# A change to a kernel

A Trainium2 kernel in raw Bass for eight cores. Each change is traced through the code before it is run; then its result is given, and at the end why.

## The inputs

From the reference program:

~~~python
D_MODEL = 1024
BATCH = 8
SEQ = 2048
DEPTH = 2
DEC_BATCH = 128
DEC_SEQ = 1
GM_HEADS = 4
GM_HEAD_DIM = D_MODEL // 8
GM_WIDTH = GM_HEADS * GM_HEAD_DIM
GM_CHUNK = 128
ML_HEADS = 4
ML_HEAD_DIM = D_MODEL // 8
ML_WIDTH = ML_HEADS * ML_HEAD_DIM
ML_CONV = 4
ML_CHUNK = 64
D_MIX = GM_WIDTH + ML_WIDTH
N_IN = 2 * GM_WIDTH + 2 * ML_WIDTH + 2 * ML_HEADS
MEM_TOKENS = 256
XA_HEADS = 4
XA_HEAD_DIM = D_MODEL // XA_HEADS
D_FF = 4 * D_MODEL
EPS = 1e-6
NEG = -1e30
def setup_inputs(seed: int = 0) -> dict:
    key = jax.random.key(seed)
    ks = iter(jax.random.split(key, 48))
    f32 = jnp.float32
    nrm = lambda shape, s: s * jax.random.normal(next(ks), shape, f32)
    gain = lambda shape: 1.0 + nrm(shape, 0.02)
    H, Dh = ML_HEADS, ML_HEAD_DIM
    return {
        "x_prompt": nrm((BATCH, SEQ, D_MODEL), 1.0),
        "x_sample": nrm((DEC_BATCH, DEC_SEQ, D_MODEL), 1.0),
        "mem_prompt": nrm((BATCH, MEM_TOKENS, D_MODEL), 1.0),
        "cache_mem_k": nrm((DEPTH, DEC_BATCH, MEM_TOKENS, XA_HEADS, XA_HEAD_DIM), 1.0),
        "cache_mem_v": nrm((DEPTH, DEC_BATCH, MEM_TOKENS, XA_HEADS, XA_HEAD_DIM), 1.0),
        "state_C": nrm((DEPTH, DEC_BATCH, H, Dh, Dh), 0.1),
        "state_n": nrm((DEPTH, DEC_BATCH, H, Dh), 0.1),
        "state_m": 2.0 + nrm((DEPTH, DEC_BATCH, H), 0.5),
        "state_conv": nrm((DEPTH, DEC_BATCH, ML_CONV - 1, ML_WIDTH), 1.0),
        "norm_mix_g": gain((DEPTH, D_MODEL)),
        "w_in": nrm((DEPTH, D_MODEL, N_IN), D_MODEL ** -0.5),
        "gm_v_norm_g": gain((DEPTH, GM_WIDTH)),
        "gm_ws": nrm((DEPTH, GM_HEADS, GM_CHUNK, GM_CHUNK), GM_CHUNK ** -0.5),
        "gm_bs": 1.0 + nrm((DEPTH, GM_HEADS, GM_CHUNK), 0.1),
        "ml_conv_w": nrm((DEPTH, ML_CONV, ML_WIDTH), 0.5),
        "ml_conv_b": nrm((DEPTH, ML_WIDTH), 0.01),
        "ml_wq": nrm((DEPTH, H, Dh, Dh), Dh ** -0.5),
        "ml_wk": nrm((DEPTH, H, Dh, Dh), Dh ** -0.5),
        "ml_wv": nrm((DEPTH, H, Dh, Dh), Dh ** -0.5),
        "ml_b_i": nrm((DEPTH, H), 0.1),
        "ml_b_f": jnp.linspace(3.0, 6.0, H, dtype=f32)[None, :] + nrm((DEPTH, H), 0.1),
        "ml_out_norm_g": gain((DEPTH, ML_WIDTH)),
        "ml_skip": 1.0 + nrm((DEPTH, ML_WIDTH), 0.1),
        "w_out": nrm((DEPTH, D_MIX, D_MODEL), D_MIX ** -0.5),
        "norm_mem_g": gain((DEPTH, D_MODEL)),
        "w_ck": nrm((DEPTH, D_MODEL, D_MODEL), D_MODEL ** -0.5),
        "w_cv": nrm((DEPTH, D_MODEL, D_MODEL), D_MODEL ** -0.5),
        "norm_xa_g": gain((DEPTH, D_MODEL)),
        "w_cq": nrm((DEPTH, D_MODEL, D_MODEL), D_MODEL ** -0.5),
        "w_co": nrm((DEPTH, D_MODEL, D_MODEL), D_MODEL ** -0.5),
        "norm_ffn_g": gain((DEPTH, D_MODEL)),
        "w_up": nrm((DEPTH, D_MODEL, D_FF), D_MODEL ** -0.5),
        "w_down": nrm((DEPTH, D_FF, D_MODEL), D_FF ** -0.5),
        "norm_f_g": gain((D_MODEL,)),
    }
~~~

## The kernel

This version passes the check below. Parts that the changes do not touch are left out, as marked.

~~~python
import math
from contextlib import ExitStack
import numpy as np
import concourse.bass as bass
import concourse.mybir as mybir
from concourse.bass_utils import run_bass_kernel_spmd
F32 = mybir.dt.float32
BF16 = mybir.dt.bfloat16
AF = mybir.ActivationFunctionType
ALU = mybir.AluOpType
AX = mybir.AxisListType
NCORES = 8
DEPTH = 2
# ... lines 14 to 23 left out
GT = 2
# ... lines 25 to 27 left out
IN_SPECS = [
# ... lines 29 to 39 left out
    ("norm_ffn_g", [DEPTH, D]), ("w_up", [DEPTH, D, DFF]), ("w_down", [DEPTH, DFF, D]),
# ... lines 41 to 72 left out
class Steps:
# ... lines 74 to 80 left out
    def inc(self, ins, l, name):
        self.done += 1
        assert self.done == self.at(l, name), name
        ins.then_inc(self.sem, 1)
def v4(ap, n=128):
    return ap.rearrange("p (h x) -> p h x", h=4)
def bc4(ap, r, n=128):
    return ap.unsqueeze(2).to_broadcast([r, 4, n])
def build_nc():
    nc = bass.Bass("TRN2", target_bir_lowering=False)
    I = {n: nc.dram_tensor(n, s, F32, kind="ExternalInput").ap() for n, s in IN_SPECS}
    O = {n: nc.dram_tensor(n, s, F32, kind="ExternalOutput").ap() for n, s in OUT_SPECS}
    with ExitStack() as top:
        def sem(name):
            return top.enter_context(nc.semaphore(name))
        base = 16640
        end = 229344
        place = [base]
        def sb(name, shape, dt, where=place):
            nbytes = int(np.prod(shape[1:])) * mybir.dt.size(dt)
            t = nc.alloc_sbuf_tensor_at(name, shape, dt, offset=where[0])
            where[0] += (nbytes + 31) // 32 * 32
            assert where[0] <= end, (name, where[0])
            return t
        xP = sb("xP", [128, NT, D], F32)
        xS = sb("xS", [NS, D], F32)
        identf = sb("identf", [128, 128], F32)
        identb = sb("identb", [128, 128], BF16)
        maskst = sb("maskst", [128, 128], F32)
        onesf = sb("onesf", [128, 128], F32)
        onesb = sb("onesb", [1, 128], BF16)
        selb = sb("selb", [128, 16, 16], F32)
        gbc = sb("gbc", [128, D], F32)
        hn = sb("hn", [128, 2, D], BF16)
        nst = sb("nst", [128, 8, 2], F32)
# ... lines 116 to 122 stand in the diff
        wv = sb("wv", [128, 4, 128], BF16, pl)
        kvo_at = [pl[0]]
        gvbc = sb("gvbc", [128, 512], F32, pl)
        pcol = sb("pcol", [128, 28], F32, pl)
        bif = sb("bif", [4, 4], F32, pl)
# ... lines 128 to 134 stand in the diff
        hT = sb("hT", [128, 3, 8, GW], BF16, pl)
        uT_at = pl[0]
        uT = sb("uT", [128, 4, GW], BF16, pl)
        vtok = sb("vtok", [128, GT, 512], BF16, pl)
        vg = sb("vg", [128, 2, 512], F32, pl)
        cacc_at = pl[0]
        cacc = sb("cacc", [128, 4, GW], F32, pl)
        kvo_at.append(pl[0])
        tht = sb("tht", [128, 4, GW], BF16, pl)
        xmb_at = pl[0]
        xmb = sb("xmb", [128, 4, GW], BF16, pl)
        par_at = []
        caT, sigo, qT, kT, Ktok = [], [], [], [], []
        for p in range(2):
            par_at.append(pl[0])
            caT.append(sb("caT%d" % p, [128, 4, GW], BF16, pl))
            sigo.append(sb("sigo%d" % p, [128, 4, GW], BF16, pl))
            qT.append(sb("qT%d" % p, [128, 4, GW], BF16, pl))
            kT.append(sb("kT%d" % p, [128, 4, GW], BF16, pl))
            Ktok.append(sb("Ktok%d" % p, [128, GT, 512], BF16, pl))
# ... lines 155 to 160 stand in the diff
        ST = sb("ST", [128, 4, 128], BF16, pl)
        mend = sb("mend", [3, 512], F32, [hct_at])
        nend = sb("nend", [4, 128], F32, [hct_at + 2048])
        Cst = sb("Cst", [128, 2, 2, 129], F32, pl)
        Cbf = sb("Cbf", [128, 2, 2, 129], BF16, pl)
        Em = sb("E", [128, 2, 4, 8], F32, pl)
        small = sb("small", [128, 2, 8, 2, 2], F32, pl)
        vst = sb("vst", [128, GT, 2], F32, pl)
        emf = sb("emf", [128, 2, 2], F32, pl)
        nflat = sb("nflat", [128, 2, 2], F32, pl)
        Gd = sb("Gd", [4, 4, GT], F32, pl)
        mc = sb("mc", [4, 1], F32, pl)
# ... lines 173 to 180 stand in the diff
        hTs = sb("hTs", [128, 8, 32], BF16, pl)
        uvs = sb("uvs", [128, 2, 128], F32, pl)
        xms = sb("xms", [128, 128], F32, pl)
        os_ = sb("os", [128, 128], F32, pl)
        zg = sb("zg", [128, 2], F32, pl)
        gs = sb("gs", [128, 24], F32, pl)
        zj = sb("zj", [128, 128], F32, pl)
        assert pl[0] <= uT_at
        pl = [uT_at]
        memt = sb("memt", [128, 2, D], F32, pl)
        assert pl[0] <= cacc_at
        pl = [cacc_at]
        rb = sb("rb", [128, 8, 128], F32, pl)
        assert pl[0] <= xmb_at
        pl = [xmb_at]
        cs = sb("cs", [128, 3, 128], F32, pl)
        n0 = sb("n0", [128, 128], F32, pl)
        assert pl[0] <= par_at[0]
        mnT = sb("mnT", [128, 8, MEM], BF16, [hT_at])
        pl = [keep]
        Wck = sb("Wck", [128, 8, D], BF16, pl)
        Wcv = sb("Wcv", [128, 8, D], BF16, pl)
        assert pl[0] <= hT_at
        C0a = sb("C0a", [128, 2, 2, 4, 128], F32, [par_at[0]])
        kvo = [sb("kvo%d" % i, [128, 512], F32, [a]) for i, a in enumerate(kvo_at)]
        C0b = sb("C0b", [128, 2, 2, 4, 128], F32, [uT_at])
        C0t = [C0a[:, 0], C0a[:, 1], C0b[:, 0], C0b[:, 1]]
        qmask = sb("qmask", [128, 4, R, R], F32, [hT_at + 8 * GW * 2])
        pl = [par_at[0] + 8192]
        mask32 = sb("mask32", [128, 32], F32, pl)
        hsum = sb("hsum", [128, 128], F32, pl)
        m0 = sb("m0", [128, 1], F32, pl)
        par = sb("par", [128, 5], F32, pl)
        prod = sb("prod", [128, 4, 128], F32, pl)
        s1 = sb("s1", [128, 128], F32, pl)
        th = sb("th", [128, 128], F32, pl)
        ca0 = sb("ca0", [128, 128], F32, pl)
        cask = sb("cask", [128, 128], F32, pl)
        cxb = sb("cxb", [128, 2, 128], BF16, pl)
        cxT = sb("cxT", [128, 2, 128], BF16, pl)
        qvk = sb("qvk", [128, 3, 128], F32, pl)
        wv_s = sb("wv_s", [128, 128], F32, pl)
        kk = sb("kk", [128, 128], F32, pl)
        vn = sb("vn", [128, 128], F32, pl)
        dg = sb("dg", [128, 128], F32, pl)
        decbc = sb("decbc", [128, 128], F32, pl)
        wvm = sb("wvm", [128, 4, 128], F32, pl)
# ... lines 228 to 239 stand in the diff
        sqf = sb("sqf", [128, 2, D], BF16, [mvT_at])
        mkT = sb("mkT", [128, 8, MEM], BF16, [hT_at])
# ... lines 242 to 248 stand in the diff
        pT = sb("pT", [128, 2, R, 4], F32, pl)
        att_s = sb("att_s", [128, 256], BF16, pl)
        attTs = sb("attTs", [128, 8, R], BF16, pl)
# ... lines 252 to 258 stand in the diff
        qb = sb("qb", [128, 2, D], F32, pl)
        Pm = sb("Pm", [128, 2, 4, R, R], F32, pq)
        Pun = sb("Pun", [128, 2, 2, MEM], F32, pl)
        Pn = sb("Pn", [128, 2, 4, MEM], BF16, pl)
        PTs = sb("PTs", [128, 2, 8, 128], BF16, pl)
        hq_s = sb("hq_s", [R, D], F32, pl)
        scT = sb("scT", [128, 2, R, 4], F32, pl)
        nsta_at = pl[0]
        nsta = sb("nsta", [128, 33, 2], F32, pl)
        assert pl[0] <= early_at
        hqd = nc.dram_tensor("hqd", [DEPTH, R, D], F32, kind="Internal").ap()
        pl = [arena]
# ... lines 271 to 280 stand in the diff
        PSB = PS[:, 3:5, :].rearrange("p a (b x) -> p a b x", b=2)
        PSC = PS[:, 5:7, :].rearrange("p a (b x) -> p a b x", b=2)
        PH = PS[:, 3, :].bitcast(BF16).rearrange("p (a h x) -> p a h x", a=2, h=4)[:, 0]
        s_bar = sem("stage_end")
        s_const = sem("constants_set")
        s_constv = sem("identb_set")
        s_x = [sem("x_loaded%d" % i) for i in range(NG)]
        s_xs = sem("xs_loaded")
        s_gbc = sem("gain_loaded")
        s_ss = sem("norm_sumsq")
        s_r0 = sem("norm_mean")
        s_rs = sem("norm_rstd")
        s_hn = sem("norm_scaled")
        s_hnT = sem("norm_transposed")
        s_hT = sem("norm_copied_out")
        s_win = {c: sem("win_loaded_%s" % c) for c in "gxuvo"}
        s_wsm = sem("wqkv_loaded")
        s_wout = sem("wout_loaded")
        s_mixc = sem("mixer_rows_loaded")
        s_prep = sem("mixer_prep_pe")
        s_prepv = sem("mixer_prep_dve")
        s_prepp = sem("mixer_prep_pool")
        s_rfull = sem("ring_filled")
        s_rf = [sem("ring_emptied%d" % i) for i in range(2)]
        s_vss = sem("v_sumsq")
        s_vr0 = sem("v_mean")
        s_vrs = sem("v_rstd")
        s_vtok = sem("v_normed")
        s_halo = sem("conv_halo_kept")
        s_xmb = sem("xm_bf16")
        s_sk = sem("skip_scaled")
        s_cv = sem("conv_tap")
        s_th = sem("conv_tanh")
# ... lines 314 to 384 left out
        s_ffull = sem("ffn_ring_filled")
        s_ff = [sem("ffn_ring_emptied%d" % i) for i in range(6)]
        s_aT = sem("ffn_squared")
        s_yo = sem("y_scaled")
        s_yst = [sem("y_stored%d" % i) for i in range(2)]
        N_MIX, N_MIXS, N_MEM, N_ATTS, N_ATT, N_FFN, N_PER = 0, 16, 17, 19, 20, 36, 53
# ... lines 391 to 397 left out
        for it in range(18):
            if it + 4 < 16:
                SQ.append(it + 4)
            if it >= 3:
                SQ.append(16 + it - 3)
# ... lines 403 to 423 left out
        def pool_rstd(e, n, rows):
            ns = nslot(n, rows)
            e.wait_ge(s_ss, sq_at(n) + 1)
            e.tensor_scalar(out=ns[:, 1:2], in0=ns[:, 0:1], scalar1=1.0 / D, scalar2=EPS,
                            op0=ALU.mult, op1=ALU.add).then_inc(s_r0, 1)
            e.wait_ge(s_r0, sq_at(n) + 1)
            e.tensor_tensor(out=ns[:, 1:2], in0=ns[:, 1:2], in1=mhalf[0:rows, 0:1],
                            op=ALU.pow).then_inc(s_rs, 1)
# ... lines 432 to 465 left out
        def pe_mixN(e, l, g, j, halves=(0, 1)):
            pe_transpose(e, l * N_PER + N_MIX + GT * g + j, 128, halves)
        def pe_mixA(e, l, g):
# ... lines 469 to 477 left out
            e.wait_ge(s_hT, 2 * (l * N_PER + N_MIX + GT * g + GT))
# ... lines 479 to 507 left out
            for c in range(2):
# ... lines 509 to 517 left out
                if g + 1 < NG:
                    pe_mixN(e, l, g + 1, 0, (c,))
# ... lines 520 to 526 left out
            for c in range(2):
# ... lines 528 to 542 left out
                if g + 1 < NG:
                    pe_mixN(e, l, g + 1, 1, (c,))
# ... lines 545 to 650 left out
        def act_mixN(e, l, g, j, halves=(0, 1)):
            n = l * N_PER + N_MIX + GT * g + j
            act_copy_out(e, n, hT[:, g % 3, :, j * 128:(j + 1) * 128], 128, halves)
        def act_mixsq(e, l, g, j):
            if l == 0:
                e.wait_ge(s_x[g], 16)
            act_sumsq(e, l * N_PER + N_MIX + GT * g + j, xP[:, GT * g + j, :], 128)
        def act_mixA(e, l, g):
# ... lines 659 to 684 left out
            for c in range(2):
# ... lines 686 to 688 left out
                if g + 1 < NG:
                    act_mixsq(e, l, g + 1, c)
# ... lines 691 to 772 left out
        def dve_prep(e, l):
            e.wait_ge(s_gbc, 16 * (4 * l + 1))
# ... lines 775 to 780 left out
        def dve_mixN(e, l, g, j):
            dve_scale(e, l * N_PER + N_MIX + GT * g + j, xP[:, GT * g + j, :], 128)
        def dve_mixA(e, l, g):
# ... lines 784 to 819 left out
            for j in range(GT):
                if g + 1 < NG:
                    dve_mixN(e, l, g + 1, j)
# ... lines 823 to 914 left out
                e.scalar_tensor_tensor(out=hT[:, g % 3, 4:8, sl], in0=sigo[p][:, :, sl], scalar=1.0, in1=hT[:, g % 3, 4:8, sl],
                                       op0=ALU.add, op1=ALU.mult).then_inc(s_y, 1)
                yield
            for j in range(GT):
                for hf in range(2):
                    e.wait_ge(s_op, 4 * G + 2 * j + hf + 1)
                    xv = xP[:, GT * g + j, hf * 512:(hf + 1) * 512]
                    e.tensor_tensor(out=xv, in0=PS[:, 5 + hf, :], in1=xv, op=ALU.add).then_inc(s_xa, 1)
                    yield
        def dve_mix_end(e, l):
            e.wait_ge(s_cst, NT * (l + 1))
            e.tensor_tensor(out=Gd[:, :, 0], in0=G3[:, GW - 1:GW].to_broadcast([4, 4]), in1=identf[0:4, 0:4],
                            op=ALU.mult).then_inc(s_mendv, 1)
            e.wait_ge(s_mends, 3 * l + 2)
            e.tensor_tensor(out=Ctmp[:], in0=Cst[:], in1=emf[:].unsqueeze(3).to_broadcast([128, 2, 2, 129]),
                            op=ALU.mult).then_inc(s_mendv, 1)
            e.wait_ge(s_mendv, 3 * l + 2)
            e.tensor_copy(out=nflat[:], in_=Ctmp[:, :, :, 128]).then_inc(s_mendv, 1)
        def pool_const(e):
            e.memset(identf[:], 0.0).then_inc(s_const, 1)
            e.wait_ge(s_const, 1)
            e.affine_select(out=identf[:], in_=identf[:], pattern=[[-1, 128]], compare_op=ALU.not_equal, fill=1.0, base=0,
                            channel_multiplier=1).then_inc(s_const, 1)
            e.memset(onesf[:], 1.0).then_inc(s_const, 1)
            e.memset(onesb[:], 1.0).then_inc(s_const, 1)
            e.wait_ge(s_const, 3)
            e.affine_select(out=maskst[:], in_=onesf[:], pattern=[[1, 128]], compare_op=ALU.is_ge, fill=0.0, base=0,
                            channel_multiplier=-1).then_inc(s_const, 1)
            e.affine_select(out=selb[:], in_=onesf[:, 0:16].unsqueeze(1).to_broadcast([128, 16, 16]),
                            pattern=[[1, 16], [-1, 16]], compare_op=ALU.is_equal, fill=0.0, base=0,
                            channel_multiplier=0).then_inc(s_const, 1)
            e.memset(mhalf[:], -0.5).then_inc(s_const, 1)
            e.affine_select(out=sel4[:].rearrange("p (a b) -> p a b", a=4), in_=onesf[0:4, :].rearrange("p (a b) -> p a b", a=4),
# ... lines 948 to 954 stand in the diff
            win("g", 2048, 2056)
            win("x", 1024, 1536)
            win("u", 0, 512)
            win("v", 512, 1024)
            win("o", 1536, 2048)
            e.dma_start(out=wq[:], in_=I["ml_wq"][l].rearrange("h d e -> d h e")).then_inc(s_wsm, 16)
            e.dma_start(out=wk[:], in_=I["ml_wk"][l].rearrange("h d e -> d h e")).then_inc(s_wsm, 16)
            e.dma_start(out=wv[:], in_=I["ml_wv"][l].rearrange("h d e -> d h e")).then_inc(s_wsm, 16)
            e.dma_start(out=bsr[:], in_=I["gm_bs"][l].rearrange("(o h) t -> o h t", o=1)).then_inc(s_wsm, 16)
            e.dma_start(out=Wout[:], in_=I["w_out"][l].rearrange("(k p) n -> p k n", p=128)).then_inc(s_wout, 16)
# ... lines 965 to 970 stand in the diff
            G = l * NG + g
            if g == NG - 1:
                e.wait_ge(s_op, 4 * (G - 1))
                SPOOL.inc(e.memset(hTs[:], 0.0), l, "hz")
            if g == 0:
                e.memset(xmT[:, :, 0:3], 0.0).then_inc(s_halo, 1)
            else:
                e.wait_ge(s_cv, 12 * G)
                e.tensor_copy(out=xmT[:, :, 0:3], in_=xmT[:, :, GW:GW + 3]).then_inc(s_halo, 1)
            yield
            yield
            yield
            b, k, _ = ring(G, RX + 1)
            e.wait_ge(s_rf[b], k + 1)
            e.tensor_copy(out=xmb[:, :, :], in_=xmT[:, :, 3:GW + 3]).then_inc(s_xmb, 1)
            yield
            for j in range(GT):
                if g + 1 < NG:
                    pool_rstd(e, l * N_PER + N_MIX + GT * (g + 1) + j, 128)
                elif j == 0:
                    pool_rstd(e, l * N_PER + N_MIXS, R)
                yield
            for j in range(GT):
                e.wait_ge(s_vss, GT * G + j + 1)
                e.tensor_scalar(out=vst[:, j, 1:2], in0=vst[:, j, 0:1], scalar1=1.0 / 512, scalar2=EPS, op0=ALU.mult,
                                op1=ALU.add).then_inc(s_vr0, 1)
                e.wait_ge(s_vr0, GT * G + j + 1)
                e.tensor_tensor(out=vst[:, j, 1:2], in0=vst[:, j, 1:2], in1=mhalf[:, 0:1], op=ALU.pow).then_inc(s_vrs, 1)
                yield
            for r in range(6):
                if g == NG - 1 and r == 3:
                    pool_ckv(e, l)
# ... lines 1003 to 1031 left out
        def sp_rows(e, l):
            def row(out, in_, **kw):
                e.dma_start(out=out, in_=in_, **kw).then_inc(s_mixc, 16)
            row(pstage[0:16, :], I["ml_conv_w"][l].rearrange("j (c p) -> (j c) p", p=128))
            row(pstage[16:20, :], I["ml_conv_b"][l].rearrange("(c p) -> c p", p=128))
            row(pstage[20:24, :], I["ml_skip"][l].rearrange("(c p) -> c p", p=128))
            row(pstage[24:28, :], I["ml_out_norm_g"][l].rearrange("(c p) -> c p", p=128))
            row(wsm[:], I["gm_ws"][l].rearrange("h t s -> t h s"))
            row(bif[:, 0:1], I["ml_b_i"][l].rearrange("(p o) -> p o", o=1))
            row(bif[:, 1:2], I["ml_b_f"][l].rearrange("(p o) -> p o", o=1))
            row(bif[:, 2:3], I["gm_ws"][l][:, 0, 0:1], allow_slow_non_contiguous=True)
            row(bif[:, 3:4], I["gm_bs"][l][:, 0:1], allow_slow_non_contiguous=True)
            row(gvbc[:], I["gm_v_norm_g"][l].partition_broadcast(128))
# ... lines 1045 to 1084 left out
        def pool_ckv(e, l):
            e.wait_ge(s_rfull, ring_z(l, 1)[2])
            for w, name, s_w in ((Wck, "w_ck", s_wck), (Wcv, "w_cv", s_wcv)):
                e.dma_start(out=w[:], in_=I[name][l].rearrange("(k p) n -> p k n", p=128)).then_inc(s_w, 16)
# ... lines 1089 to 1175 left out
        def dve_smp(e, l):
# ... lines 1177 to 1302 left out
            e.wait_ge(s_gbc, 16 * (4 * l + 3))
# ... lines 1304 to 1307 left out
        def pool_smp(e, l):
            e.wait_ge(s_mst, 64 * (l + 1))
            e.dma_start(out=Wcq[:], in_=I["w_cq"][l].rearrange("(k p) n -> p k n", p=128)).then_inc(s_wcq, 16)
# ... lines 1311 to 1316 left out
            e.dma_start(out=Wco[:], in_=I["w_co"][l].rearrange("(k p) n -> p k n", p=128)).then_inc(s_wco, 16)
            for t in range(4):
                pool_rstd(e, l * N_PER + N_ATT + t, 128)
# ... lines 1320 to 1324 left out
            pool_rstd(e, l * N_PER + N_ATTS, R)
# ... lines 1326 to 1332 left out
        def c_load(e, l, i):
            e.dma_start(out=C0t[i % 4], in_=I["sC"][l, 2 * i:2 * i + 2].rearrange("s h k v -> k s h v")).then_inc(s_c0[i % 4], 16)
        def sp_smp_rows(e, l):
# ... lines 1336 to 1339 left out
            e.dma_start(out=gbc[:], in_=I["norm_mem_g"][l].partition_broadcast(128)).then_inc(s_gbc, 16)
            b, k, _ = ring(G, RM + 1)
            e.wait_ge(s_rf[b], k + 1)
            e.dma_start(out=memt[:], in_=I["mem"].rearrange("(t p) d -> p t d", p=128)).then_inc(s_mem, 16)
            e.wait_ge(s_ca, 2 * (G + 1))
            for h in range(4):
                sl = slice(128 * h, 128 * h + 128)
                row(rb[32 * h:32 * h + 32, 0:4, :], I["ml_conv_w"][l][:, sl].partition_broadcast(32))
                for j, n in ((4, "ml_skip"), (5, "ml_out_norm_g"), (6, "gm_v_norm_g"), (7, "ml_conv_b")):
                    row(rb[32 * h:32 * h + 32, j, :], I[n][l][sl].partition_broadcast(32))
            e.wait_ge(s_szero, 3 * (l + 1))
            for h in range(4):
                sl = slice(128 * h, 128 * h + 128)
                row(cs[32 * h:32 * h + R, :, :], I["scv"][l][:, :, sl])
                row(n0[32 * h:32 * h + R, :], I["sn"][l][:, sl])
                row(m0[32 * h:32 * h + R, :], I["sm"][l][:, h:h + 1], allow_slow_non_contiguous=True)
            c_load(e, l, 0)
            c_load(e, l, 1)
        def sp_smp(e, l):
# ... lines 1359 to 1362 left out
            e.dma_start(out=gbc[:], in_=I["norm_xa_g"][l].partition_broadcast(128)).then_inc(s_gbc, 16)
            out(O["cv_s"][l][:, 0:2, :], I["scv"][l][:, 1:3, :])
# ... lines 1365 to 1398 left out
        def dve_memn(e, l):
            e.wait_ge(s_gbc, 16 * (4 * l + 2))
# ... lines 1401 to 1403 left out
        def pool_memn(e, l):
            for mt in range(2):
                pool_rstd(e, l * N_PER + N_MEM + mt, 128)
# ... lines 1407 to 1712 left out
        def dve_att(e, l):
# ... lines 1714 to 1739 left out
            for t in range(18):
# ... lines 1741 to 1755 left out
                else:
                    for hf in range(2):
                        if t == 17:
                            if hf == 0:
                                e.wait_ge(s_gbc, 16 * (4 * l + 4))
# ... lines 1761 to 1805 left out
        def pool_att(e, l):
            APOOL.inc(e.memset(att_s[:], 0.0), l, "attz")
            for t in SQ[4:-1]:
                pool_rstd(e, l * N_PER + N_ATT + t, 128 if t < 32 else R)
# ... lines 1810 to 1813 left out
        def kv_load(e, l, t):
            q = 2 * R * l + t
            e.dma_start(out=KV[:, q % 3], in_=I["ck" if t < R else "cv"][l, t % R].rearrange("(t p) d -> p t d", p=128)).then_inc(
                s_kv[q % 3], 16)
        def sp_att(e, l):
# ... lines 1819 to 1833 left out
            e.dma_start(out=gbc[:], in_=I["norm_ffn_g"][l].partition_broadcast(128)).then_inc(s_gbc, 16)
        FB = ((0, 416), (416, 832), (832, 1248), (1248, 1664), (1664, NP + R))
        FUP, FDN = 20, 34
# ... lines 1837 to 1840 left out
        def up_index(l, c):
            return 4 * (2 * FUP + FDN) * l + (2 * FUP + FDN) * (c // 2) + FUP * (c % 2)
# ... lines 1843 to 1863 left out
                             func=AF.Copy).then_inc(s_hT, 1)
        def pe_ffn(e, l):
            n = l * N_PER + N_FFN
            def fill(i):
                if i >= 6:
                    e.wait_ge(s_ff[i % 6], i // 6)
                return PS[:, i % 6, :]
            for j in range(1, 4):
                pe_ffn_turn(e, l, j)
            for fq in range(4):
                for ch in range(2):
                    c = 2 * fq + ch
                    i = up_index(l, c)
                    e.wait_ge(s_wup[c % 3], slot_value(l, c))
                    for b, (t0, t1) in enumerate(FB):
                        if c == 0:
                            e.wait_ge(s_hT, 2 * (n + min(NT + 1, (t1 + 127) // 128)))
                        for fc in range(4):
                            ps = fill(i)
                            for kk in range(8):
                                ins = e.matmul(ps[:, 0:t1 - t0], lhsT=Wup[:, c % 3, kk, fc * 128:(fc + 1) * 128],
                                               rhs=hfT[:, kk, t0:t1], start=kk == 0, stop=kk == 7)
                            ins.then_inc(s_ffull, 1)
                            i += 1
                            j = 4 + 4 * b + fc
                            if c == 0 and j <= NT:
                                pe_ffn_turn(e, l, j)
                for ch in range(2):
                    e.wait_ge(s_wdn[(2 * fq + ch) % 3], slot_value(l, 2 * fq + ch))
                e.wait_ge(s_aT, 160 * l + 40 * (fq + 1))
                for j in range(NT + 1):
                    rows = ffn_rows(j)
                    for hf in range(2):
# ... lines 1897 to 1903 stand in the diff
        def act_ffn(e, l):
            n = l * N_PER + N_FFN
            q = 160 * l
            for j in range(4):
                act_ffn_copy(e, l, j)
            act_sumsq(e, n + 15, xP[:, 15, :], 128)
            e.wait_ge(s_ss, sq_at(n + 15) + 1)
            for c in range(8):
                i = up_index(l, c)
                for b, (t0, t1) in enumerate(FB):
                    for fc in range(4):
                        if q >= 2:
                            e.wait_ge(s_aT, q - 1)
                        e.wait_ge(s_ffull, i + 1)
                        e.activation(out=rl[:, q % 2, 0:t1 - t0], in_=PS[:, i % 6, 0:t1 - t0],
                                     func=AF.Relu).then_inc(s_ff[i % 6], 1)
                        i += 1
                        q += 1
                        j = 4 + 4 * b + fc
                        if c == 0 and j <= NT:
                            act_ffn_copy(e, l, j)
        def add_index(l, fq, j):
            return up_index(l, 2 * fq) + 2 * FUP + 2 * j + 1
        def act_final(e, t):
            n = DEPTH * N_PER + t
            rows = ffn_rows(t)
            i = add_index(DEPTH - 1, 3, t)
            e.wait_ge(s_ff[i % 6], i // 6 + 1)
            if t >= 2:
                e.wait_ge(s_yo, t - 1)
            e.activation(out=hn[0:rows, n % 2, :], in_=ffn_x(t), func=AF.Square,
                         accum_out=nst[0:rows, n % 8, 0:1]).then_inc(s_ss, 1)
        def dve_ffn_scale(e, l, j):
            n = l * N_PER + N_FFN
            e.wait_ge(s_hnT, 2 * (n + j - 1))
            dve_scale(e, n + j, ffn_x(j), ffn_rows(j))
        def dve_ffn(e, l):
            for j in range(2, NT + 1):
                dve_ffn_scale(e, l, j)
            for fq in range(4):
                i = up_index(l, 2 * fq) + 2 * FUP
                for j in range(NT + 1):
                    for hf in range(2):
                        xv = ffn_x(j)[:, hf * 512:(hf + 1) * 512]
                        e.wait_ge(s_ffull, i + 1)
                        e.tensor_tensor(out=xv, in0=PS[0:ffn_rows(j), i % 6, :], in1=xv, op=ALU.add).then_inc(s_ff[i % 6], 1)
# ... lines 1950 to 1955 stand in the diff
            n = DEPTH * N_PER + t
            rows = ffn_rows(t)
            if t == 0:
                e.wait_ge(s_gbc, 16 * (4 * DEPTH + 1))
            e.wait_ge(s_rs, n + 1)
            if t >= 2:
                e.wait_ge(s_yst[t % 2], 16 * (t // 2))
            e.scalar_tensor_tensor(out=yo[0:rows, t % 2, :], in0=ffn_x(t), scalar=nst[0:rows, n % 8, 1:2], in1=gbc[0:rows, :],
                                   op0=ALU.mult, op1=ALU.mult).then_inc(s_yo, 1)
        def load_up(e, l, c):
            e.dma_start(out=Wup[:, c % 3], in_=I["w_up"][l][:, c * 512:(c + 1) * 512].rearrange(
                "(k p) n -> p k n", p=128)).then_inc(s_wup[c % 3], 16)
# ... lines 1968 to 1974 stand in the diff
            for c in range(3):
                load_dn(c)
            q = 160 * l
            for c in range(8):
                i = up_index(l, c)
                if c > 0:
                    e.wait_ge(s_ffull, i)
                    if c % 2 == 1 and c + 2 < 8:
                        load_up(e, l, c + 2)
                    if c % 2 == 0:
                        if c + 2 < 8:
                            load_up(e, l, c + 2)
                        load_dn(c + 1)
                        if c + 2 < 8:
                            load_dn(c + 2)
                for b, (t0, t1) in enumerate(FB):
                    for fc in range(4):
                        e.wait_ge(s_ff[i % 6], i // 6 + 1)
                        e.tensor_tensor(out=aT[:, 4 * (c % 2) + fc, t0:t1], in0=rl[:, q % 2, 0:t1 - t0],
# ... lines 1994 to 1999 stand in the diff
            e.wait_ge(s_constv, 1)
# ... lines 2001 to 2007 stand in the diff
                    if g + 1 < NG:
                        merge(pe_mixB(e, l, g), 12, pe_mixA(e, l, g + 1), 22)
                    else:
                        merge(pe_mixB(e, l, g), 12, pe_memn(e, l), 2)
                pe_mix_end(e, l)
                nb += 1
                barrier(e, nb)
                lead("abbbaaa", pe_smp(e, l), NSMP, pe_memkv(e, l), NMK)
                nb += 1
                barrier(e, nb)
                merge(pe_att(e, l), NATT, pe_atts(e, l), NATS)
                pe_ffn_turn(e, l, 0)
                nb += 1
# ... lines 2021 to 2032 stand in the diff
                e.wait_ge(s_prepv, 2 * (l + 1))
                for _ in act_mixA(e, l, 0):
                    pass
                for g in range(NG):
                    if g + 1 < NG:
                        merge(act_mixB(e, l, g), 12, act_mixA(e, l, g + 1), 22)
                    else:
                        merge(act_mixB(e, l, g), 12, act_memn(e, l), 2)
                act_mix_end(e, l)
                nb += 1
                barrier(e, nb)
                lead("abbbaaa", act_smp(e, l), NSMP, act_memkv(e, l), NMK)
                nb += 1
                barrier(e, nb)
                merge(act_att(e, l), NATT, act_atts(e, l), NATS)
                act_att_end(e, l)
                nb += 1
# ... lines 2050 to 2055 stand in the diff
                act_final(e, t)
        def dve_program(e):
            nb = 0
            e.wait_ge(s_const, 8)
# ... lines 2060 to 2066 stand in the diff
                for g in range(NG):
                    if g + 1 < NG:
                        merge(dve_mixB(e, l, g), 12, dve_mixA(e, l, g + 1), 22)
                    else:
                        merge(dve_mixB(e, l, g), 12, dve_memn(e, l), 2)
                dve_mix_end(e, l)
                nb += 1
                barrier(e, nb)
                lead("aaabbba", dve_smp(e, l), NSMP, dve_memkv(e, l), NMK)
                nb += 1
                barrier(e, nb)
                merge(dve_att(e, l), NATT, dve_atts(e, l), NATS)
                nb += 1
                barrier(e, nb)
                dve_ffn(e, l)
                if l + 1 < DEPTH:
                    nb += 1
                    barrier(e, nb)
        def pool_program(e):
            nb = 0
# ... lines 2087 to 2093 stand in the diff
                for g in range(NG):
                    if g + 1 < NG:
                        merge(pool_mixB(e, l, g), 12, pool_mixA(e, l, g + 1), 22)
                    else:
                        merge(pool_mixB(e, l, g), 12, pool_memn(e, l), 2)
                pool_smp_rows(e, l)
                nb += 1
                barrier(e, nb)
                pool_smp(e, l)
                nb += 1
                barrier(e, nb)
                pool_att(e, l)
                nb += 1
                barrier(e, nb)
                pool_ffn(e, l)
                if l + 1 < DEPTH:
                    nb += 1
                    barrier(e, nb)
            for t in range(NT + 1):
                pool_rstd(e, DEPTH * N_PER + t, 128 if t < NT else R)
        def sp_program(e):
            nb = 0
            e.dma_start(out=gbc[:], in_=I["norm_mix_g"][0].partition_broadcast(128)).then_inc(s_gbc, 16)
            for l in range(DEPTH):
                if l == 0:
                    for g in range(NG):
                        if g == 2:
                            e.wait_ge(s_win["u"], 16)
                        e.dma_start(out=xP[:, GT * g:GT * g + GT, :],
                                    in_=I["xp"][GW * g:GW * (g + 1), :].rearrange("(t p) d -> p t d", p=128)).then_inc(s_x[g], 16)
# ... lines 2124 to 2131 stand in the diff
                barrier(e, nb)
                sp_smp(e, l)
                nb += 1
                barrier(e, nb)
                sp_att(e, l)
                nb += 1
                barrier(e, nb)
                e.wait_ge(s_hn, (l + 1) * N_PER)
# ... lines 2140 to 2145 stand in the diff
                rows = 128 if t < NT else R
                e.wait_ge(s_yo, t + 1)
                e.dma_start(out=O["y_p"][t * 128:(t + 1) * 128, :] if t < NT else O["y_s"],
                            in_=yo[0:rows, t % 2, :]).then_inc(s_yst[t % 2], 16)
            e.wait_ge(s_yst[0], 16 * 9)
            e.wait_ge(s_yst[1], 16 * 8)
        with nc.Block() as block:
            @block.tensor
            def _(e):
                pe_program(e)
            @block.scalar
            def _(e):
                act_program(e)
            @block.vector
            def _(e):
                dve_program(e)
            @block.gpsimd
            def _(e):
                pool_program(e)
            @block.sync
            def _(e):
                sp_program(e)
    return nc
_NC_CACHE = {}
def kernel(**inputs):
    f32 = lambda a: np.ascontiguousarray(np.asarray(a, dtype=np.float32))
    inp = {k: f32(v) for k, v in inputs.items()}
    if "nc" not in _NC_CACHE:
        _NC_CACHE["nc"] = build_nc()
    nc = _NC_CACHE["nc"]
    wnames = [n for n, _ in IN_SPECS[9:]]
    in_maps = []
    for cid in range(NCORES):
# ... lines 2179 to 2192 left out
        in_maps.append({k: np.ascontiguousarray(v) for k, v in m.items()})
# ... lines 2194 to 2212 left out
~~~

## The check

Each version is built for the chip and then run in the instruction-level simulator with its race detector on. The run must end, and the outputs must be finite and agree with the reference within bounds. A version can fail by a data race, a semaphore race, a deadlock, NaN or inf, wrong values, a read of memory that it has not written, or a refusal by the build. The simulator fills memory that was never written with NaN and refuses most reads of bytes that still belong to an earlier tile.

## Change 1, to the kernel above

~~~diff
--- before.py
+++ after.py
@@ -116,7 +116,8 @@
         sel4 = sb("sel4", [4, 128], F32)
         mhalf = sb("mhalf", [128, 4], F32)
         arena = place[0]
-        pl = [arena]
+        blk = end - 23712
+        pl = [blk]
         Wout = sb("Wout", [128, 8, D], BF16, pl)
         wq = sb("wq", [128, 4, 128], BF16, pl)
         wk = sb("wk", [128, 4, 128], BF16, pl)
@@ -128,7 +129,8 @@
         kvo_at.append(pl[0])
         WsT = sb("WsT", [128, 4, 128], BF16, pl)
         bsr = sb("bsr", [1, 4, 128], BF16, pl)
-        keep = pl[0]
+        assert pl[0] == end
+        keep = arena
         pl = [keep]
         Win = sb("Win", [128, 8, NIN], BF16, pl)
         hT_at = pl[0]
@@ -155,6 +157,7 @@
         rest_at = pl[0]
         cV = sb("cV", [128, 2, GT, 2, 2, 129], BF16, pl)
         xmT = sb("xmT", [128, 4, GW + 3], F32, pl)
+        cask_at = pl[0]
         caskip = sb("caskip", [128, 4, GW], F32, pl)
         hct_at = pl[0]
         hct = sb("hct", [128, 2, 512], BF16, pl)
@@ -173,8 +176,8 @@
         out_at = pl[0]
         Gm = sb("G", [4, 4, GW], F32, pl)
         Ctmp = sb("Ctmp", [128, 2, 2, 129], F32, pl)
-        mixer_end = pl[0]
-        pa = [cacc_at]
+        assert pl[0] <= blk
+        pa = [cask_at]
         wsm = sb("wsm", [128, 4, 128], F32, pa)
         pstage = sb("pstage", [28, 128], F32, pa)
         pl = [hT_at + 2 * 8 * GW * 2]
@@ -228,12 +231,14 @@
         ymix = sb("ymix", [128, 2, 128], BF16, pl)
         ymixTs = sb("ymixTs", [128, 8, R], BF16, pl)
         sample_end = pl[0]
-        early_at = end - 16384 - 2 * 4096
+        early_at = blk - 16384 - 2 * 4096
+        assert early_at <= cask_at
         pl = [early_at]
         Wcq = sb("Wcq", [128, 8, D], BF16, pl)
         mvT_at = pl[0]
         mkb = sb("mkb", [128, 2, D], BF16, pl)
         mvb = sb("mvb", [128, 2, D], BF16, pl)
+        assert pl[0] == blk
         assert sample_end <= early_at
         mvT = sb("mvT", [128, 8, MEM], BF16, [mvT_at])
         sqj = sb("sqj", [128, D], BF16, [mvT_at + 4096])
@@ -242,7 +247,7 @@
         WqT = sb("WqT", [128, 2, D], BF16, [mvT_at + 4096])
         Aw = sb("Aw", [128, 8, D], BF16, [keep])
         Wco = sb("Wco", [128, 8, D], BF16, [keep + 16384])
-        pl = [arena]
+        pl = [blk]
         Bw = sb("Bw", [128, 8, D], BF16, pl)
         hxTs = sb("hxTs", [128, 8, R], BF16, pl)
         hxT = sb("hxT", [128, 2, 8, 128], BF16, pl)
@@ -252,7 +257,6 @@
         p_sb = sb("p_sb", [64, MEM], F32, pl)
         sst = sb("sst", [64, 4], F32, pl)
         sms = sb("sms", [128, 4, 3, 2], F32, pl)
-        assert pl[0] <= keep
         pl = [hT_at]
         KV = sb("KV", [128, 3, 2, D], F32, pl)
         pq = [pl[0]]
@@ -271,10 +275,12 @@
         hfT = sb("hfT", [128, 8, NP + R], BF16, pl)
         aT = sb("aT", [128, 8, NP + R], BF16, pl)
         Wup = sb("Wup", [128, 3, 8, 512], BF16, [early_at])
-        Wdn = sb("Wdn", [128, 3, 4, 1024], BF16, pl)
+        Wdn = [sb("Wdn%d" % i, [128, 4, 1024], BF16, pl) for i in range(2)]
+        assert pl[0] <= nsta_at
+        pl = [blk]
+        Wdn.append(sb("Wdn2", [128, 4, 1024], BF16, pl))
         rl = sb("rl", [128, 2, 512], F32, pl)
         yo = sb("yo", [128, 2, D], F32, pl)
-        assert pl[0] <= nsta_at
         PS = top.enter_context(nc.psum_tensor("PS", [128, 8, 512], F32))
         PT = PS[:, 7, :].bitcast(BF16).rearrange("p (a b x) -> p a b x", a=2, b=4)
         PF = [PS[:, 7 - i, :].bitcast(BF16)[:, 0:512].rearrange("p (b x) -> p b x", b=4) for i in range(2)]
@@ -948,7 +954,7 @@
                             pattern=[[1, 4], [0, 32]], compare_op=ALU.is_equal, fill=0.0, base=0,
                             channel_multiplier=-1).then_inc(s_const, 1)
             e.wait_ge(s_const, 8)
-        def pool_prep(e, l):
+        def pool_mix_loads(e, l):
             def win(c, c0, c1):
                 e.dma_start(out=Win[:, :, c0:c1], in_=I["w_in"][l][:, c0:c1].rearrange("(k p) n -> p k n", p=128)).then_inc(
                     s_win[c], 16)
@@ -965,6 +971,9 @@
             e.wait_ge(s_mixc, 160 * (l + 1))
             e.affine_select(out=wsm[:], in_=wsm[:], pattern=[[0, 4], [-1, 128]], compare_op=ALU.is_ge, fill=0.0, base=0,
                             channel_multiplier=1).then_inc(s_prepp, 1)
+        def pool_prep(e, l):
+            if l == 0:
+                pool_mix_loads(e, l)
             e.memset(Cst[:], 0.0).then_inc(s_cset, 1)
             e.memset(Cbf[:], 0.0).then_inc(s_cset, 1)
         def pool_mixA(e, l, g):
@@ -1897,7 +1906,7 @@
                         ps = fill(i)
                         for fc in range(8):
                             ins = e.matmul(ps[0:rows, :], lhsT=aT[:, fc, j * 128:j * 128 + rows],
-                                           rhs=Wdn[:, (2 * fq + fc // 4) % 3, fc % 4, hf * 512:(hf + 1) * 512],
+                                           rhs=Wdn[(2 * fq + fc // 4) % 3][:, fc % 4, hf * 512:(hf + 1) * 512],
                                            start=fc == 0, stop=fc == 7)
                         ins.then_inc(s_ffull, 1)
                         i += 1
@@ -1950,6 +1959,9 @@
                         i += 1
                     if l == DEPTH - 1 and fq == 3 and j > 0:
                         dve_final(e, j - 1)
+                    if l + 1 < DEPTH and fq == 3 and j in (6, 8):
+                        e.wait_ge(s_gbc, 16 * (4 * (l + 1) + 1))
+                        dve_mixN(e, l + 1, 0, (j - 6) // 2)
             if l == DEPTH - 1:
                 dve_final(e, NT)
         def dve_final(e, t):
@@ -1968,7 +1980,7 @@
         def pool_ffn(e, l):
             n = l * N_PER + N_FFN
             def load_dn(c):
-                e.dma_start(out=Wdn[:, c % 3], in_=I["w_down"][l][c * 512:(c + 1) * 512, :].rearrange(
+                e.dma_start(out=Wdn[c % 3][:], in_=I["w_down"][l][c * 512:(c + 1) * 512, :].rearrange(
                     "(k p) n -> p k n", p=128)).then_inc(s_wdn[c % 3], 16)
             load_up(e, l, 2)
             pool_rstd(e, n + 15, 128)
@@ -1994,6 +2006,11 @@
                                         in1=rl[:, q % 2, 0:t1 - t0], op=ALU.mult).then_inc(s_aT, 1)
                         i += 1
                         q += 1
+            if l + 1 < DEPTH:
+                e.wait_ge(s_ffull, up_index(l, 7) + FUP)
+                pool_mix_loads(e, l + 1)
+                for j in range(GT):
+                    pool_rstd(e, (l + 1) * N_PER + N_MIX + j, 128)
         def pe_program(e):
             nb = 0
             e.wait_ge(s_const, 8)
@@ -2001,7 +2018,7 @@
             for l in range(DEPTH):
                 pe_prep(e, l)
                 for j in range(GT):
-                    pe_mixN(e, l, 0, j)
+                    pe_mixN(e, l, 0, j, (0, 1) if l == 0 or j > 0 else (1,))
                 for _ in pe_mixA(e, l, 0):
                     pass
                 for g in range(NG):
@@ -2021,12 +2038,13 @@
                 barrier(e, nb)
                 pe_ffn(e, l)
                 if l + 1 < DEPTH:
+                    pe_mixN(e, l + 1, 0, 0, (0,))
                     nb += 1
                     barrier(e, nb)
         def act_program(e):
             nb = 0
             for l in range(DEPTH):
-                for j in range(GT):
+                for j in range(GT if l == 0 else 0):
                     act_mixsq(e, l, 0, j)
                 for j in range(GT):
                     act_mixN(e, l, 0, j)
@@ -2050,6 +2068,10 @@
                 barrier(e, nb)
                 act_ffn(e, l)
                 if l + 1 < DEPTH:
+                    for j in range(GT):
+                        i = add_index(l, 3, j)
+                        e.wait_ge(s_ff[i % 6], i // 6 + 1)
+                        act_mixsq(e, l + 1, 0, j)
                     nb += 1
                     barrier(e, nb)
             for t in range(NT + 1):
@@ -2060,7 +2082,7 @@
             e.tensor_copy(out=identb[:], in_=identf[:]).then_inc(s_constv, 1)
             for l in range(DEPTH):
                 dve_prep(e, l)
-                for j in range(GT):
+                for j in range(GT if l == 0 else 0):
                     dve_mixN(e, l, 0, j)
                 for _ in dve_mixA(e, l, 0):
                     pass
@@ -2087,7 +2109,7 @@
             pool_const(e)
             for l in range(DEPTH):
                 pool_prep(e, l)
-                for j in range(GT):
+                for j in range(GT if l == 0 else 0):
                     pool_rstd(e, l * N_PER + N_MIX + j, 128)
                 for _ in pool_mixA(e, l, 0):
                     pass
@@ -2124,8 +2146,6 @@
                         if g == 0:
                             sp_rows(e, l)
                     e.dma_start(out=xS[:], in_=I["xs"]).then_inc(s_xs, 16)
-                else:
-                    sp_rows(e, l)
                 sp_smp_rows(e, l)
                 sp_mix_end(e, l)
                 nb += 1
@@ -2140,6 +2160,9 @@
                 gain = I["norm_mix_g"][l + 1] if l + 1 < DEPTH else I["norm_f_g"]
                 e.dma_start(out=gbc[:], in_=gain.partition_broadcast(128)).then_inc(s_gbc, 16)
                 if l + 1 < DEPTH:
+                    e.wait_ge(s_ffull, up_index(l, 7) + FUP)
+                    e.wait_ge(s_aT, 160 * (l + 1))
+                    sp_rows(e, l + 1)
                     nb += 1
                     barrier(e, nb)
             for t in range(NT + 1):
~~~

### Trace

1. Hunks, in order.
 - The weight block (Wout to bsr) moves to `blk = end - 23712`; `keep = arena`.
 - wsm and pstage move from cacc to caskip (`cask_at`).
 - `early_at` and the attention block (Bw to sms) become relative to `blk`.
 - Wdn splits: slots 0 and 1 stay low; slot 2, rl and yo go to `blk`.
 - `pool_mix_loads` is split out of `pool_prep`. For layer 1 it runs at the end of `pool_ffn`, with two `pool_rstd`.
 - DVE scales layer 1's first two tiles in fq 3 at j = 6 and 8; ACT takes their sums of squares after its relus; PE transposes half 0 of tile 0 before the barrier.
 - SP issues `sp_rows(l+1)` before that barrier.

2. Block size in bytes: Wout 16384, wq/wk/wv 3072 (19456), gvbc 2048 (21504), pcol 128 (padded), bif 32 (21664), WsT and bsr 2048: 23712. With blk = 205632, the block ends at 229344 and `pl[0] == end` holds. The three kvo tiles hold 2048 bytes each; the one at WsT ends exactly at `end`.

3. Low area. base 16640 + xP 65536 + xS 4096 + constants through mhalf gives arena = 98144. Win is 8·2056·2 = 32896, so hT_at = 131040. With GW = 256 the list gives rest_at 180192, xmT at 184320, cask_at 188480, caskip to 192576, and Ctmp to 202560, below blk. early_at = 205632 − 24576 = 181056, not above cask_at. Those asserts hold.

4. Attention and FFN space. From hT_at: KV to 155616, qb 163808, Pun 167904, Pn 172000, PTs 176096, hq_s 180192, scT 180704 = nsta_at, nsta to 180992, at most 181056. FFN: hfT 98144–131168, aT to 164192, Wdn0 and Wdn1 to 180576, at most 180704. Block side: Wdn2, rl, yo = 20480; Bw to sms = 23168. Both fit 23712.

5. Who reads the new Wdn names? PE uses `Wdn[(2 * fq + fc // 4) % 3][:, fc % 4, ...]`, and the load uses `Wdn[c % 3][:]`. Chunks 6 and 7 in fq 3 use slots 0 and 1; slot 2 (chunk 5) is last read in fq 2. The names and shapes agree.

6. Do the early loads hit live FFN data read by PE? Pool and SP wait for `up_index(l, 7) + FUP` = 242 + 20 = 262. Fills 242..261 are the ups of chunk 7, so hfT and Wup are finished, and PE's in-order matmuls put fq 2's downs before them. Win ends at 131040, before aT at 131168. wsm and pstage (188480–191040) lie in finished Wup; gvbc and bif lie over yo and beyond, unused in layer 0. PE's reads are covered.

7. Does the same hold for rl? rl is at blk + 8192 to blk + 12288, and Wout covers blk to blk + 16384. ACT writes rl; Pool reads it in `in1=rl[:, q % 2, 0:t1 - t0], op=ALU.mult).then_inc(s_aT, 1)`. Pool reaches that read only after `s_ff`, so ACT's writes are finished. Pool's own reads at q = 158 and 159 remain.

8. The Pool tail after q = 159 is `e.wait_ge(s_ffull, up_index(l, 7) + FUP)`. Value 262 was reached before ACT could relu fill 261, hence before Pool's last multiply started, so it says nothing about that multiply's completion. Then come five win DMAs, wq, wk, wv, bsr and `e.dma_start(out=Wout[:], ...)`. No wait stands among them; `s_mixc` comes only after Wout. The completion of the last two multiplies is carried by s_aT = 160, which Pool never waits for here.

9. Does the Pool queue order this? The Trainium skill's GPSIMD page states that completion gates whatever waits on the semaphore and does not hold back the next Pool instruction: a Q7 core goes on while others still work. Its PSUM page says a sequencer waits only for dispatch of earlier instructions. SWDGE descriptors come from a pair of Q7 cores, and no wait here covers the last reads of rl. The DMA's write to rl's bytes is unordered with those reads. SP does have `e.wait_ge(s_aT, 160 * (l + 1))`, but its rows touch no rl byte, and it does not gate Wout.

10. Deadlock around DVE's stop at j = 6? ACT needs adds for tiles 0 and 1: add_index(0,3,0) = 263, slot 5, value 44, and slot 5's fills 5, 11, ..., 263 are 44 fills. Pool's rstd needs the affine_select, which needs s_mixc = 320 (ten rows per layer); SP needs s_aT 160, which Pool has already issued. gbc: the fifth load gives 80, and SP issues it after s_hn = 53. No cycle.

11. hn and nst. n = 53 and 54 use hn slots 1 and 0 and nst slots 5 and 6. The transposes of n = 51 and 52 precede the fq 3 fills on PE. DVE reads xP only after s_rs, which rests on ACT's wait for the adds.

12. PE's early half. Chunk 0's last wait, s_hT 2·(36+17) = 106, means every FFN copy out of banks 6 and 7 has ended before `pe_mixN(e, l + 1, 0, 0, (0,))`. ACT copies that half after the barrier, into hT over dead aT. Which bank `pe_prep` uses between the halves is in lines left out; no claim is made.

13. wsm under caskip: the writer of caskip is left out, but it needs layer values computed after PE's prep, and ACT has `s_prepv` first.

14. Weighing: arithmetic, space and semaphore counts hold. The one fault found is Wout's DMA over rl with nothing ordering it after Pool's last multiplies. It depends on whether same-queue order is accepted there, since SWDGE issue follows the multiply on Pool and nine DMAs precede it. A data race is the likelier forecast.

Verdict before the run: it fails with a data race (chance of passing: 42 in 100).

### Result

The version failed with a data race.

~~~text
RaceCondition: Single-core race (core 0)
WRITE(Wout_56) without proper synchronization with prior op READ(rl_177) which is Pool instruction #447, but this WRITE is only synchronized with Pool instructions through #446. The current op is SDMA packets on SWDGE queue 0 (qPoolDynamic) engines 0,1,2,3,4,5,6,7,8,9,10,11,12,13,14,15 (#39 on engine 0).
Prior Instruction I-23043 :  PL TensorTensor out=[dt.bfloat16@aT_172_set+14048:[[16512, 128], [1, 400]]] in=[dt.float32@rl_177_set:[[1024, 128], [1, 400]], dt.float32@rl_177_set:[[1024, 128], [1, 400]]] op=AluOpType.mult  update:S[ffn_squared]++1
Current Instruction I-23056 :  PL DMACopy out=[dt.bfloat16@Wout_56_set:[[8192, 128], [1024, 8], [1, 1024]]] in=[dt.float32@w_out_set+1048576:[[1024, 128], [131072, 8], [1, 1024]]] queue=qPoolDynamic mode=Copy oob_is_err=True cce_op=AluOpType.bypass single_packet=False ant_dge_precooked=False  update:S[wout_loaded]+=16
~~~

## Trying a fix

Step 8 found it. Prior READ #447 writes aT at 14048 = 6·2064 + 1664: q = 158, rl slot 0; #446 is q = 157. The WRITE is Wout's DMA. Pool must wait for s_aT 160, which also covers q = 159, before pool_mix_loads.

~~~diff
--- before.py
+++ after.py
@@ -2009,4 +2009,5 @@
             if l + 1 < DEPTH:
                 e.wait_ge(s_ffull, up_index(l, 7) + FUP)
+                e.wait_ge(s_aT, 160 * (l + 1))
                 pool_mix_loads(e, l + 1)
                 for j in range(GT):
~~~

Each layer has 8 · 5 · 4 = 160 multiplies, so count 160 proves both last reads of rl complete before any weight DMA is issued. The increments come from multiplies already issued on Pool, so no deadlock arises, and layer 1's increments follow on the same queue. No space changes. The remaining risk is a second fault in lines left out, chiefly the bank that pe_prep uses between the transpose halves or the output of act_sumsq. Chance of passing: 82 in 100.

The patched version passed the check.

The pass confirms that waiting for count 160 closes the race; the patched version was not run on a chip. It cures the fault and keeps the early loads. "Pool must wait ... before pool_mix_loads" is too strict: of those loads, the Wout DMA alone touches `rl`, so a wait just before it would serve. The patch gives up any overlap of the nine earlier DMAs with the last multiplies.

## Why change 1 failed

Pool's queue order did not put the Wout DMA after multiply #447 for the checker: the message shows this, and the Trainium skill's GPSIMD page says that completion gates whatever waits on the semaphore and does not hold back the next Pool instruction. Before the change these loads ran after `barrier(e, nb)`, whose body is not printed. Whether a chip is exposed too, neither the message nor that page shows.

The trace in hindsight. The forecast was right, and steps 7 and 8 decided it. One number is false: step 3 ends Ctmp at 202560, below blk, but from caskip's end at 192576 the printed sizes (Gm alone takes 4096 bytes) bring Ctmp to 205632, which is blk itself, so `assert pl[0] <= blk` holds with no byte to spare. The slip changes no conclusion. The other byte sums, 262, fill 263 with slot value 44, 80, 320 and 106 recount correctly. Step 13, on caskip's writer, and the bank question in step 12 rested on left-out lines; the patched version's pass shows that the checker found nothing in those two places. The result settles step 14's doubt whether queue order on Pool would be accepted: it is not.

To carry over. When Pool loads are moved ahead of a barrier onto bytes that Pool's own compute just read or wrote, check that a wait covers the completion count of the last such instruction, because neither Pool program order nor a producer's semaphore reached earlier does so.
